# Hybrid layer step: masked attention, gated linear recurrence, spatial gating, output projection

A Trainium2 kernel in Tile, and a series of changes to it. Each change is traced through the code, then its result is given.

The kernel normalises and transposes the tokens into resident `h` tiles, then projects them block by block through weights split into high and low parts, with TensorE accumulating in PSUM. `attention` handles six pairs of heads: `qk_layout` builds the key and query tiles, and `attn_head` computes scores, exponentials on ScalarE, masks on VectorE and the products with the values. `hgrn` runs a chunked recurrence per head with decode steps between heads, `sgu` does the spatial gating, and `out_proj` contracts everything with `w_out`. Attention and recurrence rows pass to the end through the DRAM scratch `y_d`. SBUF tiles share slots by tag (`big` 16, `pq` 5, `s2` 6, `s2b` 2), and tracked dependencies order the engines and the reuse of each slot.

## The inputs

The reference program's inputs, by name, type and shape:

~~~text
x_prompt: float32 [1, 1024, 1024]
x_sample: float32 [8, 1, 1024]
cache_k: float32 [1, 8, 2048, 12, 64]
cache_v: float32 [1, 8, 2048, 12, 64]
state_hgrn: float32 [1, 8, 6, 128, 128]
norm_g: float32 [1, 1024]
w_in: float32 [1, 1024, 7680]
q_norm_g: float32 [1, 768]
k_norm_g: float32 [1, 768]
sgu_ln_g: float32 [1, 512]
sgu_ln_b: float32 [1, 512]
sgu_w: float32 [1, 8, 128, 128]
sgu_b: float32 [1, 8, 128]
hgrn_lb_logits: float32 [1, 768]
hgrn_norm_g: float32 [1, 768]
w_out: float32 [1, 2048, 1024]
~~~

## The kernel

This version passes the check below. Parts that the changes do not touch are left out, as marked.

~~~python
from contextlib import ExitStack
import numpy as np
import concourse.bass as bass
import concourse.tile as tile
from concourse import mybir
F32 = mybir.dt.float32
F32R = mybir.dt.float32r
BF16 = mybir.dt.bfloat16
U8 = mybir.dt.uint8
AF = mybir.ActivationFunctionType
ALU = mybir.AluOpType
AX = mybir.AxisListType
PSUM = bass.MemoryType.PSUM
DRAM = bass.MemoryType.DRAM
P = 128
D = 1024
KD = D // P
S = 1024
NT = S // P
NS = 8
L = S + NS
TC = L // 3
NW = 256
HA = 12
E = 64
CB = 512
HC = 6
EPS = 1e-6
WB = 2048
OFF_Q, OFF_K, OFF_V, OFF_AZ = 0, 768, 1536, 2304
OFF_BU, OFF_BV, OFF_BZ = 3072, 3584, 4096
OFF_CQ, OFF_CF, OFF_CI, OFF_CZ = 4608, 5376, 6144, 6912
LEVELS = (32, 8, 2)
RUNS = ((0, 1, 3), (3, 3, 1), (4, 2, 2))
NEG = -3.0e38
BIG = 3.0e38
LIM = 43.0
N_BIG, N_S2, N_S2B, N_PQ, N_W, N_WL, N_GT, N_RAW, N_E = 16, 6, 2, 5, 4, 4, 2, 6, 3
def _count(d):
    d = np.asarray(d)
    c = ((d >= 0) & (d <= 128)).astype(np.float32)
    c += ((d >= 0) & (d <= 512) & (d % 4 == 0))
    c += ((d >= 0) & (d <= 2048) & (d % 16 == 0))
    return c.astype(np.float32)
def shape_constants():
    i = np.arange(P)
    o = np.arange(NT)
    c = {}
    c["ident"] = np.eye(P, dtype=np.float32)
    tok = 4 * (i % 32) + i // 32
    cm = np.zeros((P, NT, P), np.float32)
    near = _count(P * o[None, :, None] + tok[None, None, :] - i[:, None, None])
    cm[:, 0:5] = near[:, [0, 0, 1, 2, 3]]
    cm[:, 5] = _count(4 * (P + i[None, :] - i[:, None])) * (i[None, :] // 32 + 4 - i[:, None] // 32 > 1)
    c["cmask"] = cm
    cq = _count(P * (NT - 1 - o)[None, :, None] + tok[:, None, None] - i[None, None, :])
    c["nmask"] = np.where(cq > 0, 0.0, NEG).astype(np.float32)
    lm = np.zeros((P, 96 + 192 + 16 + P), np.float32)
    lm[:, 0:96] = i[:, None] // 32 < 1 + np.arange(96) // 32
    for li, w in enumerate(LEVELS[1:]):
        for blk, (k, q) in enumerate(((0, 1), (1, 2), (2, 3), (1, 3), (0, 2), (0, 3))):
            t = (4 * w * np.arange(8 // w)[:, None] + q * w + np.arange(w)[None, :]).reshape(-1)
            o = 96 + 96 * li + 16 * blk
            lm[:, o:o + 16] = np.tile((i[:, None] % 32 // (4 * w) == t // (4 * w)) & (i[:, None] // w % 4 == k), 2)
# ... lines 65 to 75 left out
def hybrid_step(tc, ins, outs, parts=("A", "D", "B", "C", "O"), dbg=None):
# ... lines 77 to 81 left out
    def mm(out, lhsT, rhs, start, stop):
        nc.tensor.matmul(out, lhsT=lhsT, rhs=rhs, start=start, stop=stop)
    with tc.tile_pool(name="const", bufs=1) as cp, tc.tile_pool(name="sb", bufs=1) as sb, \
            tc.tile_pool(name="ps", bufs=1, space=PSUM) as pm:
        def wk(nm, shape=(P, L), dt=F32):
            return sb.tile(list(shape), dt, tag="big", name=nm, bufs=N_BIG)
        def inp(nm, shape=(P, L), dt=F32):
            return sb.tile(list(shape), dt, tag="big", name=nm, bufs=N_BIG)
        def s2(nm, dt=F32, shape=(P, 512)):
            return sb.tile(list(shape), dt, tag="s2", name=nm, bufs=N_S2)
        def ee(nm, shape=(P, 512), dt=F32):
            return sb.tile(list(shape), dt, tag="e", name=nm, bufs=N_E)
        def s2b(nm, dt=F32, shape=(P, 512)):
            return sb.tile(list(shape), dt, tag="s2b", name=nm, bufs=N_S2B)
        def pq(nm, shape=(P, 512), dt=F32):
            return sb.tile(list(shape), dt, tag="pq", name=nm, bufs=N_PQ)
        def small(nm, n, p=P, dt=F32, bufs=2, tag=None):
            return sb.tile([p, n], dt, tag=tag or f"sm{n}", name=nm, bufs=bufs)
        def psum(tag, nm, bufs, n=512):
            return pm.tile([P, n], F32, tag=tag, name=nm, bufs=bufs)
        def p_proj(nm):
            return psum("proj", nm, 2)
        def p_tr(nm):
            return psum("tr", nm, 1)
        def p_st(nm):
            return psum("st", nm, 4)
        def p_pv(nm):
            return psum("pv", nm, 1)
        def p_dk(nm):
            return psum("tr", nm, 1)
        def p_big(nm):
            return psum("st", nm, 4)
        tc.keep_in_program_order(nc.scalar.preload_act_table_set("natural_log_exp_and_others"))
        def gate(dst, ps, nm):
            t = small(nm, TC, tag="gt", bufs=N_GT)
            nc.vector.tensor_scalar(dst, ps, -LIM, None, ALU.max)
            nc.scalar.activation(t, dst, AF.Exp, scale=-1.0)
            nc.scalar.activation(t, t, AF.Ln, bias=1.0)
            nc.scalar.activation(t, t, AF.Exp, scale=-1.0)
            nc.vector.tensor_tensor(dst, dst, t, ALU.mult)
        def rstd(out, ss, scale, tmp, t2):
            nc.vector.tensor_scalar(tmp, ss, scale, EPS, ALU.mult, ALU.add)
            nc.scalar.activation(out, tmp, AF.Ln)
            nc.scalar.activation(out, out, AF.Exp, scale=-0.5)
            nc.vector.tensor_tensor(t2, out, out, ALU.mult)
            nc.vector.scalar_tensor_tensor(tmp, tmp, -0.5, t2, ALU.mult, ALU.mult)
            nc.vector.scalar_tensor_tensor(out, tmp, 1.5, out, ALU.add, ALU.mult)
        ident = cp.tile([P, P], F32, name="ident")
        nc.scalar.dma_start(ident, ins["ident"])
        ones = cp.tile([P, P], F32, name="ones")
        nc.gpsimd.memset(ones, 1.0)
        eps = cp.tile([P, 1], F32, name="eps")
        nc.vector.memset(eps, EPS)
        tiny = cp.tile([P, 1], F32, name="tiny")
        nc.vector.memset(tiny, 1.0e-37)
        ysT = cp.tile([P, 2 * KD, NS], F32, name="ysT")
# ... lines 138 to 140 left out
        def load_w(cols, nm):
            blk = []
            for i in range(KD // 2):
                hi = sb.tile([P, 2, NW], F32R, tag="whi", name=f"wh_{nm}_{i}", bufs=N_W)
                lo = sb.tile([P, 2, NW], F32R, tag="wlo", name=f"wl_{nm}_{i}", bufs=N_WL)
                raw = sb.tile([P, 2, NW], F32, tag="raw", name=f"wr_{nm}_{i}", bufs=N_RAW)
# ... lines 147 to 154 left out
        hs = cp.tile([P, KD, NS], F32, name="hs")
        h_t = [[sb.tile([P, 4, L], F32R, tag="h", name=f"h{w}{j}", bufs=4) for j in range(2)] for w in range(2)]
        def h_sl(w, k, sl):
            return h_t[w][k // 4][:, k % 4, sl]
        g_bc = wk("g_bc", (P, D))
        nc.scalar.dma_start(g_bc, ins["norm_g"].partition_broadcast(P)[:, 0, :])
        for t in (0, NT, *range(1, NT)):
# ... lines 162 to 180 left out
            for j in range(2):
# ... lines 182 to 186 left out
                lo = h_t[1][j][:, :, t * P:t * P + n]
                nc.scalar.copy(hi, ps[:, :, :n])
                nc.vector.tensor_tensor(lo, ps[:, :, :n], hi.bitcast(F32), ALU.subtract)
                if t == NT:
                    nc.vector.tensor_copy(hs[:, 4 * j:4 * j + 4, :], ps[:, :, :n])
        def wsl(blk, k, a, b):
            hi, lo, _ = blk[k // 2]
            return hi[:, k % 2, a:b], lo[:, k % 2, a:b]
        def proj_nat(blk, t, out):
            for k in range(KD):
                whi, wlo = wsl(blk, k, 0, NW)
                sl = slice(t * P, (t + 1) * P)
                mm(out, h_sl(0, k, sl), whi, k == 0, False)
                mm(out, h_sl(0, k, sl), wlo, False, False)
                mm(out, h_sl(1, k, sl), whi, False, k == KD - 1)
        def rows8(ps, K, i0=0, n=None):
            n = n or len(K)
            for i, (rows, w) in enumerate(K, i0):
                g = 32 * (i % 4)
                mm(ps[g:g + NS, :NW], rows, w, i < 4, i >= n - 4)
        def add_groups(dst, ps):
            nc.scalar.copy(dst, ps[32:32 + NS, :NW])
            for g in (64, 96, 0):
                nc.vector.tensor_tensor(dst, ps[g:g + NS, :NW], dst, ALU.add)
        def proj_nat_s(blk, nm):
            ps = p_proj(f"pss_{nm}")
            rows8(ps, [(hs[:, k, :], blk[k // 2][2][:, k % 2, :]) for k in range(KD)])
            dst = small(f"sd_{nm}", NW, NS, tag="sdst")
            add_groups(dst, ps)
            return dst
        def proj_T(blk, a, c, out):
            for k in range(KD):
                whi, wlo = wsl(blk, k, a, a + P)
                sl = slice(c * TC, (c + 1) * TC)
                mm(out, whi, h_sl(0, k, sl), k == 0, False)
                mm(out, whi, h_sl(1, k, sl), False, False)
                mm(out, wlo, h_sl(0, k, sl), False, k == KD - 1)
        new_k, new_v = (outs[n][0, 0].rearrange("s h e -> s (h e)") for n in ("o_kp", "o_vp"))
        masks = sb.tile([P, 2, NT, P], BF16, tag="mask", name="masks", bufs=1)
        cmask, nmask = (masks[:, i].rearrange("p a b -> p (a b)") for i in range(2))
        tc.keep_in_program_order(nc.gpsimd.dma_start(masks[:, 0], ins["cmask"]))
        tc.keep_in_program_order(nc.gpsimd.dma_start(masks[:, 1], ins["nmask"]))
        qkg = cp.tile([P, 2, 6], F32, name="qkg")
        tc.keep_in_program_order(nc.scalar.dma_start(qkg[:, 0, :], ins["q_norm_g"][0].rearrange("(a p) -> p a", p=P)))
        tc.keep_in_program_order(nc.scalar.dma_start(qkg[:, 1, :], ins["k_norm_g"][0].rearrange("(a p) -> p a", p=P)))
        def qk_proj(p, blk=None):
            blk = blk or load_w([(OFF_Q + p * P, P), (OFF_K + p * P, P)], f"qk{p}")
            kg = small(f"kg{p}", P, bufs=1, tag="kg")
            nc.sync.dma_start(kg, ins["k_norm_g"][:, p * P:(p + 1) * P].partition_broadcast(P)[:, 0, :])
            st = proj_nat_s(blk, f"qk{p}")
            nats = [inp(f"nat{p}_{i}", (P, 4, NW)) for i in range(2)]
            for g in range(4):
                ps = p_proj(f"pqk{p}_{g}").rearrange("p (a b) -> p a b", a=2)
                for j in range(2):
                    proj_nat(blk, 2 * g + j, ps[:, j, :])
                sq = pq(f"sq{p}_{g}")
                nc.scalar.activation(sq, ps.rearrange("p a b -> p (a b)"), AF.Square)
                ss = small(f"ss{p}_{g}", 24)
                nc.vector.tensor_reduce(ss[:, 0:8], sq.rearrange("p (a e) -> p a e", e=E), AX.X, ALU.add)
                rstd(ss[:, 8:16], ss[:, 0:8], 1.0 / E, ss[:, 16:24], ss[:, 0:8])
                nat = nats[g // 2][:, 2 * (g % 2):2 * (g % 2) + 2, :]
                nc.vector.tensor_tensor(nat.rearrange("p a (b e) -> p (a b) e", e=E),
                                        ps.rearrange("p a (b e) -> p (a b) e", e=E),
                                        ss[:, 8:16, None].to_broadcast([P, 8, E]), ALU.mult)
                ko = pq(f"ko{p}_{g}", (P, 2, P))
                nc.gpsimd.tensor_tensor(ko, nat[:, :, P:NW], kg[:, None, :].to_broadcast([P, 2, P]), ALU.mult)
                nc.sync.dma_start(new_k[2 * g * P:(2 * g + 2) * P, p * P:(p + 1) * P]
                                  .rearrange("(a q) c -> q a c", q=P), ko)
            if p == 0:
                nc.vector.tensor_scalar_mul(qkg[:, 0, :], qkg[:, 0, :], E ** -0.5)
            gs = pq(f"gs{p}", (NS, 2 * NW))
            nc.scalar.dma_start(gs[:, 0:P], ins["q_norm_g"][:, p * P:(p + 1) * P].partition_broadcast(NS)[:, 0, :])
            nc.scalar.dma_start(gs[:, P:NW], ins["k_norm_g"][:, p * P:(p + 1) * P].partition_broadcast(NS)[:, 0, :])
            nc.vector.tensor_scalar_mul(gs[:, 0:P], gs[:, 0:P], E ** -0.5)
            nc.scalar.activation(gs[:, NW:], st, AF.Square)
            ss = small(f"sss{p}", 24)
            nc.vector.tensor_reduce(ss[0:NS, 0:4], gs[:, NW:].rearrange("p (a e) -> p a e", e=E), AX.X, ALU.add)
            rstd(ss[0:NS, 8:12], ss[0:NS, 0:4], 1.0 / E, ss[0:NS, 16:20], ss[0:NS, 0:4])
            s3 = st.rearrange("p (a e) -> p a e", e=E)
            nc.vector.tensor_tensor(s3, s3, ss[0:NS, 8:12, None].to_broadcast([NS, 4, E]), ALU.mult)
            nc.vector.tensor_tensor(st, st, gs[:, 0:NW], ALU.mult)
            nc.sync.dma_start(qkv_d[0:2, :, p * P:(p + 1) * P].rearrange("a b c -> b a c"),
                              st.rearrange("p (a c) -> p a c", a=2))
            nc.sync.dma_start(s_out("o_ks")[:, p * P:(p + 1) * P], st[:, P:NW])
            return nats
        def s_out(n):
            return outs[n][0, :, 0].rearrange("b h e -> b (h e)")
        VW = 2 * (E + 1)
        def v_proj(sp):
            blk = load_w([(OFF_V + sp * NW, NW)], f"v{sp}")
            st = proj_nat_s(blk, f"v{sp}")
            V = []
            for j in range(2):
                vh = inp(f"vh{sp}_{j}", (P, NT, VW), F32R)
                vl = inp(f"vl{sp}_{j}", (P, NT, P), F32R)
                nc.gpsimd.memset(vh.rearrange("p t (h e) -> p t h e", h=2)[:, :, :, E].bitcast(F32), 1.0)
                V.append((vh, vl))
            for g in range(4):
                ps = p_proj(f"pv{sp}_{g}").rearrange("p (a b) -> p a b", a=2)
                for j in range(2):
                    proj_nat(blk, 2 * g + j, ps[:, j, :])
                vr = pq(f"vr{sp}_{g}", (P, 2, NW))
                nc.scalar.copy(vr, ps)
                nc.sync.dma_start(new_v[2 * g * P:(2 * g + 2) * P, sp * NW:(sp + 1) * NW]
                                  .rearrange("(a q) c -> q a c", q=P), vr)
                if g < 2:
                    nc.sync.dma_start(v_d[2 * g * P:(2 * g + 2) * P, sp * NW:(sp + 1) * NW]
                                      .rearrange("(a q) c -> q a c", q=P), vr)
                for j in range(2):
                    vh, vl = V[j]
                    t2 = slice(2 * g, 2 * g + 2)
                    hi = vh[:, t2, :].rearrange("p a (h e) -> p a h e", h=2)[:, :, :, 0:E]
                    src = vr[:, :, j * P:(j + 1) * P].rearrange("p a (h e) -> p a h e", h=2)
                    nc.scalar.copy(hi, src)
                    nc.gpsimd.tensor_tensor(vl[:, t2, :].rearrange("p a (h e) -> p a h e", h=2), src,
                                            hi.bitcast(F32), ALU.subtract)
            nc.sync.dma_start(qkv_d[2, :, sp * NW:(sp + 1) * NW], st)
            nc.sync.dma_start(s_out("o_vs")[:, sp * NW:(sp + 1) * NW], st)
            return V
        def v_far(p):
            vr = pq(f"vf{p}", (P, 4, P))
            nc.sync.dma_start(vr, v_d[:, p * P:(p + 1) * P].rearrange("(k r) c -> k r c", r=4))
            fh = ee(f"fh{p}", (P, 4, VW), F32R)
            fl = (pq if p % 2 else ee)(f"fl{p}", (P, 4, P), F32R)
            nc.gpsimd.memset(fh.rearrange("p t (h e) -> p t h e", h=2)[:, :, :, E].bitcast(F32), 1.0)
            hi = fh.rearrange("p a (h e) -> p a h e", h=2)[:, :, :, 0:E]
            src = vr.rearrange("p a (h e) -> p a h e", h=2)
            nc.scalar.copy(hi, src)
            nc.gpsimd.tensor_tensor(fl.rearrange("p a (h e) -> p a h e", h=2), src, hi.bitcast(F32), ALU.subtract)
            return fh, fl
        def az_proj(sp):
            blk = load_w([(OFF_AZ + sp * NW, NW)], f"az{sp}")
            Z = [inp(f"az{sp}_{j}") for j in range(2)]
            for j in range(2):
                for c in range(3):
                    ps = p_proj(f"paz{sp}_{j}_{c}")
                    proj_T(blk, j * P, c, ps[:, :TC])
                    gate(Z[j][:, c * TC:(c + 1) * TC], ps[:, :TC], f"azt{sp}_{j}_{c}")
                nc.scalar.copy(ysT[:, 2 * sp + j, :], Z[j][:, S:L])
            return Z
        def qk_layout(p, nats):
            T = {(n, h): wk(f"{n}{p}_{h}", (P if n in ("KK", "QQ") else E + 1, S), F32R)
                 for h in range(2) for n in ("KK", "K1", "QQ", "Q1")}
            for h in range(2):
                nc.sync.dma_start(T["K1", h][E:E + 1, :].bitcast(F32).rearrange("o (a b) -> o a b", b=P),
                                  ones[0:1, None, :].to_broadcast([1, NT, P]))
            for w in (1, 0):
                for half in range(2):
                    ps = p_tr(f"tr{p}_{w}_{half}")
                    for i in range(4):
                        nc.tensor.transpose(ps[:, i * P:(i + 1) * P], nats[half][:, i, (w * P):(w + 1) * P], ident)
                    cs = slice(half * 512, half * 512 + 512)
                    for h in range(2):
                        r = slice(h * E, (h + 1) * E)
                        o = slice((1 - h) * E, (2 - h) * E)
                        g = qkg[r, w, p:p + 1]
                        a = T["KK" if w else "QQ", h]
                        dst = a[o, cs] if w else T["Q1", h][0:E, cs]
                        src, hi, lo = ps[r, :], a[r, cs], dst
                        if not w:
                            src = src.rearrange("p (b i r) -> p b r i", b=4, r=4)
                            hi, lo = (x.rearrange("p (b r i) -> p b r i", b=4, r=4) for x in (hi, lo))
                        nc.scalar.activation(hi, src, AF.Copy, scale=g)
                        for i in range(1 if w else 4):
                            x = (lo, src, hi) if w else [x[:, :, i] for x in (lo, src, hi)]
                            nc.vector.scalar_tensor_tensor(x[0], x[1], g, x[2].bitcast(F32), ALU.mult, ALU.subtract)
                        cp_dst = T["K1", h][0:E, cs] if w else a[o, cs]
                        nc.sync.dma_start(cp_dst.bitcast(F32), a[r, cs].bitcast(F32))
            return [[T[n, h] for n in ("KK", "QQ", "K1", "Q1")] for h in range(2)]
        GROUPS = ([[(0, 0, 4)], [(3, 3, 1), (1, 1, 3)], [(2, 2, 2)]],
                  [[(4, 4, 4)], None, [(7, 7, 1), (5, 5, 3)], [(6, 6, 2), (3, 4, 1)]])
        def attn_head(p, h, tiles, V, F, z):
# ... lines 359 to 361 left out
            for qc in range(2):
                M = small(f"M{p}_{h}_{qc}", 12, tag="M")
# ... lines 364 to 375 left out
                M = M[:, 8:12] if qc else M[:, 0:8:2]
# ... lines 377 to 381 left out
            for qc in range(2):
# ... lines 383 to 385 left out
                for gi, parts in enumerate(groups):
# ... lines 387 to 389 left out
                    if parts is None:
                        for r in range(4):
                            q4 = [x[:, 512:S].rearrange("p (b r i) -> p b r i", b=4, r=4)[:, :, r, :] for x in (QQ, Q1)]
                            prods.append((slice(r * P, (r + 1) * P), slice(r, 512, 4), q4, fh[:, r], fl[:, r],
                                          lambda m, r=r: pv4[0:m, :, r, :]))
                        o = 512
                    else:
                        for kb, q0, nb in parts:
                            qs = slice(q0 * P, (q0 + nb) * P)
                            c0 = (q0 - 4 * qc) * P
                            prods.append((slice(o, o + nb * P), slice(kb * P, (kb + 1) * P), [QQ[:, qs], Q1[:, qs]],
                                          vh[:, kb], vl[:, kb], lambda m, c0=c0, n=nb * P: pv[0:m, c0:c0 + n]))
                            o += nb * P
                    for cols, ks, (qa, qb), _, _, _ in prods:
                        mm(st[:, cols], KK[:, ks], qa, True, False)
                        mm(st[:, cols], K1[:, ks], qb, False, True)
                    plo = s2(f"pl{nm}", F32R)
                    nc.scalar.activation(st[:, :o], st[:, :o], AF.Exp)
                    if parts is None:
                        s3 = st.rearrange("p (r j) -> p r j", r=4)
                        nc.vector.scalar_tensor_tensor(s3, s3, BIG, cmask[:, None, 5 * P:6 * P].to_broadcast([P, 4, P]),
                                                       ALU.min, ALU.mult)
                    elif parts[-1][0] == 3:
                        for c, m in ((0, P), (2 * P, 2 * P)):
                            n = 2 * P - c // 2
                            nc.vector.scalar_tensor_tensor(st[:, c:c + n], st[:, c:c + n], BIG, cmask[:, m:m + n],
                                                           ALU.min, ALU.mult)
                    else:
                        m0 = P if len(parts) == 1 else 0
                        nc.vector.scalar_tensor_tensor(st[:, :o], st[:, :o], BIG, cmask[:, m0:m0 + o], ALU.min, ALU.mult)
                    phi = s2(f"ph{nm}", F32R)
                    nc.scalar.copy(phi[:, :o], st[:, :o])
                    nc.vector.tensor_tensor(plo[:, :o], st[:, :o], phi[:, :o].bitcast(F32), ALU.subtract)
                    for i, (cols, _, _, v, l, out) in enumerate(prods):
                        v1 = v[:, h * (E + 1):(h + 1) * (E + 1)]
                        mm(out(E + 1), v1, phi[:, cols], gi == 0 and i == 0, False)
                        mm(out(E), l[:, h * E:(h + 1) * E], phi[:, cols], False, False)
                        mm(out(E + 1), v1, plo[:, cols], False, gi == len(groups) - 1 and i == len(prods) - 1)
                r = slice(h * E, (h + 1) * E)
                cs = slice(qc * 512, qc * 512 + 512)
                yo, rd = (s2b(f"{n}{p}_{h}_{qc}") for n in ("yo", "rd"))
                dr = yo[E:E + 1, :]
                nc.scalar.copy(yo[0:E, :], pv[0:E, :])
                nc.scalar.activation(dr, pv[E:E + 1, :], AF.Ln)
                nc.scalar.activation(dr, dr, AF.Exp, scale=-1.0)
                pb = p_big(f"pb{p}_{h}_{qc}")
                mm(pb[0:E, :], ones[E:E + 1, 0:E], dr, True, True)
                nc.vector.tensor_tensor(rd[r, :].rearrange("p (b i r) -> p b r i", b=4, r=4),
                                        *(x[0:E, :].rearrange("p (b r i) -> p b r i", b=4, r=4) for x in (yo, pb)), ALU.mult)
                nc.vector.tensor_tensor(z[r, cs], z[r, cs], rd[r, :], ALU.mult)
        def attn_core(p, nats, V, z, tiles=None):
            tiles = tiles or qk_layout(p, nats)
            F = v_far(p)
            for h in range(2):
                attn_head(p, h, tiles[h], V, F, z)
            nc.sync.dma_start(y_d[p * P:(p + 1) * P, :], z[:, :S])
        def attention():
            for sp in range(3):
                n0 = qk_proj(2 * sp, blk_first if sp == 0 else None)
                tiles = qk_layout(2 * sp, n0)
                V = v_proj(sp)
                Z = az_proj(sp)
                attn_core(2 * sp, n0, V[0], Z[0], tiles)
                n1 = qk_proj(2 * sp + 1)
                attn_core(2 * sp + 1, n1, V[1], Z[1])
        U32, U16 = mybir.dt.uint32, mybir.dt.uint16
        osT = cp.tile([P, HC, NS], F32, name="osT")
        zsT = cp.tile([P, HC, NS], F32, name="zsT")
        gn = cp.tile([P, HC], F32, name="gn")
        tc.keep_in_program_order(nc.scalar.dma_start(gn, ins["hgrn_norm_g"][0].rearrange("(h v) -> v h", v=P)))
        lb = cp.tile([P, HC], F32, name="lb")
        lb1 = cp.tile([P, HC], F32, name="lb1")
        tc.keep_in_program_order(nc.scalar.dma_start(lb, ins["hgrn_lb_logits"][0].rearrange("(h v) -> v h", v=P)))
        nc.vector.tensor_tensor(lb, lb, lb, ALU.subtract)
        nc.scalar.activation(lb, lb, AF.Exp)
        nc.vector.reciprocal(lb1, lb)
        nc.vector.tensor_tensor(lb, lb, lb1, ALU.mult)
        nc.vector.tensor_tensor(lb, lb, lb, ALU.subtract)
        nc.vector.tensor_scalar(lb1, lb, 1.0, None, ALU.subtract)
        st_out = outs["o_hp"][0, 0].rearrange("h k v -> k h v")
        st_in = ins["state_hgrn"][0].rearrange("b h k v -> h k b v")
        st_new = outs["o_hs"][0].rearrange("b h k v -> h k b v")
        def c_proj_qf(h):
            blk = load_w([(OFF_CQ + h * P, P), (OFF_CF + h * P, P)], f"cqf{h}")
            f, q, kk = inp(f"f{h}"), inp(f"q{h}"), inp(f"k{h}")
            for j, dst in ((1, kk), (0, q)):
                for c in range(3):
                    ps = p_proj(f"pc{h}_{j}_{c}")
                    proj_T(blk, j * P, c, ps[:, :TC])
                    cs = slice(c * TC, (c + 1) * TC)
                    if j == 0:
                        gate(q[:, cs], ps[:, :TC], f"qt{h}_{c}")
                    else:
                        nc.scalar.activation(kk[:, cs], ps[:, :TC], AF.Exp, scale=-1.0)
                if j == 1:
                    nc.vector.tensor_scalar(kk, kk, 2.0 ** 62, None, ALU.min)
                    nc.scalar.activation(f, kk, AF.Ln, bias=1.0)
                    nc.scalar.activation(f, f, AF.Exp, scale=-1.0)
                    for c in range(3):
                        cs = slice(c * TC, (c + 1) * TC)
                        t = small(f"ft{h}_{c}", TC, tag="gt", bufs=N_GT)
                        nc.vector.scalar_tensor_tensor(t, kk[:, cs], 1.0, f[:, cs], ALU.add, ALU.mult)
                        nc.vector.scalar_tensor_tensor(f[:, cs], t, 2.0, f[:, cs], ALU.subtract, ALU.mult)
            nc.vector.scalar_tensor_tensor(kk, kk, lb1[:, h:h + 1], f, ALU.mult, ALU.mult)
            nc.scalar.activation(f, f, AF.Identity, scale=lb1[:, h:h + 1], bias=lb[:, h:h + 1])
# ... lines 495 to 500 left out
        def c_proj_i(hp):
            blk = load_w([(OFF_CI + hp * NW, NW)], f"ci{hp}")
            st = proj_nat_s(blk, f"ci{hp}")
            nc.sync.dma_start(qkv_d[3, :, hp * NW:(hp + 1) * NW], st)
            V = [inp(f"V{hp}_{j}", (P, NT, P)) for j in range(2)]
            for g in range(4):
                ps = p_proj(f"pi{hp}_{g}").rearrange("p (a b) -> p a b", a=2)
                for j in range(2):
                    proj_nat(blk, 2 * g + j, ps[:, j, :])
                for j in range(2):
                    nc.scalar.copy(V[j][:, 2 * g:2 * g + 2, :], ps[:, :, j * P:(j + 1) * P])
            return V
        def c_proj_z(hp):
            blk = load_w([(OFF_CZ + hp * NW, NW)], f"cz{hp}")
            Z = [inp(f"cz{hp}_{j}") for j in range(2)]
            for j in range(2):
                for c in range(3):
                    ps = p_proj(f"pcz{hp}_{j}_{c}")
                    proj_T(blk, j * P, c, ps[:, :TC])
                    gate(Z[j][:, c * TC:(c + 1) * TC], ps[:, :TC], f"czt{hp}_{j}_{c}")
            for j in range(2):
                nc.scalar.copy(zsT[:, 2 * hp + j, :], Z[j][:, S:L])
            return Z
        def levels(nm, b, q, f, G, H):
            T = []
            for li, w in enumerate(LEVELS):
                n = 64 // w
                t = s2(f"T{nm}_{li}", shape=(P, 640))
                K = t[:, 0:256]
                Q = t[:, 256:640].rearrange("p (b n w) -> p b n w", b=6, w=w)
# ... lines 531 to 547 left out
        def c_head(h, q, f, kk, qw, V, z, At, lmask, dmask):
# ... lines 549 to 564 left out
            for half in range(2):
# ... lines 566 to 575 left out
                for c0 in (0, 2):
# ... lines 577 to 582 left out
                    for c2 in range(2):
                        for r in range(3):
                            ks = slice(32 * r, 32 * r + 32)
                            K, Q = T[0]
# ... lines 587 to 598 left out
                    A, C = At[g0 // 2 % 2]
# ... lines 600 to 609 left out
                    nc.vector.tensor_tensor(A.rearrange("p (c g s) -> p c g s", c=2, s=32), C3[:, :, None, :].to_broadcast([P, 2, 4, 32]),
                                            lmask[:, None, 304:432].rearrange("p c (g s) -> p c g s", s=32).to_broadcast([P, 2, 4, 32]),
                                            ALU.mult)
                    nc.vector.copy_predicated(A3[0:96, :, 32:], lmask[0:96, None, 0:96].bitcast(U16).to_broadcast([96, 2, 96]), l0[0:96])
                    for c2 in range(2):
                        g = g0 + c2
                        ls = slice((c0 + c2) * P, (c0 + c2 + 1) * P)
                        mm(po[:, ls], V[:, g, :], A3[:, c2, :], True, S0 is None)
                        if S0 is not None:
                            mm(po[:, ls], S0, eG[:, g * P:(g + 1) * P], False, True)
                        S1 = small(f"S{h}_{g}", P, tag="S", bufs=2)
                        if S0 is None:
                            nc.vector.tensor_copy(S1, ls2[:, c2, :])
                        else:
                            nc.vector.scalar_tensor_tensor(S1, S0, eL[:, g:g + 1], ls2[:, c2, :], ALU.mult, ALU.add)
                        S0 = S1
                sq = s2b(f"csq{h}_{half}")
                nc.scalar.activation(sq, po, AF.Square)
                nc.vector.scalar_tensor_tensor(z[:, b], po, gn[:, h:h + 1], z[:, b], ALU.mult, ALU.mult)
                pn = p_st(f"pn{h}_{half}")
                mm(pn, ones, sq, True, True)
                nc.scalar.activation(sq, pn, AF.Ln, scale=1.0 / P, bias=eps)
                nc.scalar.activation(pn, sq, AF.Exp, scale=-0.5)
                nc.vector.tensor_tensor(z[:, b], z[:, b], pn, ALU.mult)
            nc.sync.dma_start(st_out[:, h, :], S0)
            nc.sync.dma_start(y_d[(HC + h) * P:(HC + h + 1) * P, :], z[:, :S])
        def to_columns(rows, nm):
            sb_ = pq(f"{nm}s", (P, 2, P))
            nc.scalar.copy(sb_, rows[:, 0:256].rearrange("p (a b) -> p a b", a=2))
            pt = p_tr(nm)
            for i in range(2):
                nc.tensor.transpose(pt[:, i * P:(i + 1) * P], sb_[:, i, :], ident)
            return pt[:, 0:256].rearrange("p (b c) -> p b c", c=32)
        def c_step(h, q, f, kk, qw):
            qs = qw[:, 0:3 * NS].rearrange("p (a b) -> p a b", a=3)
            pd = p_tr(f"pd{h}")
            for b4 in range(2):
                bs = slice(4 * b4, 4 * b4 + 4)
                vb, ss = (pq(f"{n}{h}_{b4}", (P, 4, P)) for n in ("vb", "ss"))
                nc.sync.dma_start(vb, qkv_d[3, bs, h * P:(h + 1) * P].partition_broadcast(P))
                nc.sync.dma_start(ss, st_in[h][:, bs])
                nc.vector.tensor_tensor(vb, vb, qs[:, 2, bs, None].to_broadcast([P, 4, P]), ALU.mult)
                nc.vector.tensor_tensor(ss, ss, qs[:, 1, bs, None].to_broadcast([P, 4, P]), ALU.mult)
                nc.vector.tensor_tensor(ss, ss, vb, ALU.add)
                nc.sync.dma_start(st_new[h][:, bs], ss)
                for b_ in range(4):
                    b = 4 * b4 + b_
                    mm(pd[32 * b_:32 * b_ + 32, b4 * P:(b4 + 1) * P], qw[:, b:b + 32], ss[:, b_, :], True, True)
            nc.scalar.copy(osT[:, h, :], to_columns(pd, f"pdt{h}s")[:, :, 0])
        def hgrn():
            cm = sb.tile([P, 1024], F32, tag="mask", name="cmat", bufs=1)
            lmask, dmask = cm[:, 640:856].bitcast(BF16), cm[:, 856:872].bitcast(BF16)
            nc.gpsimd.dma_start(lmask, ins["lmask"])
            nc.gpsimd.dma_start(dmask, ins["dmask"])
            nc.gpsimd.memset(cm[:, 512:640], 0.0)
            At = [(cm[:, 256 * j:256 * j + 256], cm[:, 512 + 64 * j:576 + 64 * j]) for j in range(2)]
            for hp in range(3):
                V = c_proj_i(hp)
                a = c_proj_qf(2 * hp)
                Z = c_proj_z(hp)
                c_head(2 * hp, *a, V[0], Z[0], At, lmask, dmask)
                c_step(2 * hp, *a)
                decode(2 * hp)
                a = c_proj_qf(2 * hp + 1)
                c_head(2 * hp + 1, *a, V[1], Z[1], At, lmask, dmask)
                c_step(2 * hp + 1, *a)
                decode(2 * hp + 1)
            n = HC * NS
            sq = pq("ssq", (P, n))
            nc.scalar.activation(sq, osT.rearrange("p h b -> p (h b)"), AF.Square)
            pn = p_tr("pns")
            mm(pn[:, :n], ones, sq, True, True)
            nc.scalar.activation(sq, pn[:, :n], AF.Ln, scale=1.0 / P, bias=eps)
            nc.scalar.activation(sq, sq, AF.Exp, scale=-0.5)
            nc.vector.tensor_tensor(osT, osT, sq.rearrange("p (h b) -> p h b", b=NS), ALU.mult)
            nc.vector.tensor_tensor(osT, osT, gn[:, :, None].to_broadcast([P, HC, NS]), ALU.mult)
            nc.vector.tensor_tensor(ysT[:, 10:16, :], osT, zsT, ALU.mult)
        def sgu():
# ... lines 688 to 691 left out
            for j in range(2):
# ... lines 693 to 695 left out
                g4 = slice(4 * j, 4 * j + 4)
                nc.vector.tensor_tensor(wn[:, g4, :], ps, triu[:, None, :].to_broadcast([P, 4, P]), ALU.mult)
            lnw = small("lnw", 8, tag="M").rearrange("p (a c) -> p a c", a=2)
            nc.scalar.dma_start(lnw[:, 0, :], ins["sgu_ln_g"][0].rearrange("(c p) -> p c", p=P))
# ... lines 700 to 754 left out
            U = []
# ... lines 756 to 786 left out
        for nm in ("dcnt",):
            cns[nm] = cp.tile(list(ins[nm].shape), F32, name=nm)
            tc.keep_in_program_order(nc.scalar.dma_start(cns[nm], ins[nm]))
        def decode(p):
            ROWS = ((P, 1920, 1), (96, 1536, 4), (96, 0, 16))
            ch = slice(p * P, (p + 1) * P)
            def dk(nm, shape=(P, 4, P)):
                return pq(nm, shape)
            def rows(cache, new, bb, nm):
                for kind, (n, r0, step) in enumerate(ROWS):
                    t = dk(f"{nm}{p}_{bb}_{kind}")
                    src = cache[0].rearrange("b r h e -> r b (h e)")[r0:r0 + n * step, 4 * bb:4 * bb + 4, ch]
                    nc.sync.dma_start(t[0:n], src[0:n * step:step])
                    if kind == 1:
                        nc.sync.dma_start(t[n:n + 1], new[None, 4 * bb:4 * bb + 4, ch])
                        n += 1
                    yield kind, n, t
# ... lines 804 to 841 left out
        def out_proj(U):
            w_o = ins["w_out"][0].rearrange("(k p) n -> p k n", p=P)
            y_p, y_s = outs["o_yp"][0], outs["o_ys"].rearrange("b o d -> (b o) d")
            KO = 2 * KD
            order = [0, 1, 2, 3, 4, 5, 10, 11, 12, 13, 14, 15, 6, 7, 8, 9]
            def load_wo(nb):
                W = []
                if nb % 2:
                    wh, wl = (sb.tile([P, KO, NW], F32R, tag="h", name=f"wo{n}{nb}", bufs=4) for n in "hl")
                for i in range(8):
# ... lines 852 to 857 left out
                    raw = sb.tile([P, 2, NW], F32, tag="raw", name=f"wro_{nb}_{i}", bufs=N_RAW)
# ... lines 859 to 865 left out
            YT = [s2(f"y{i}", shape=(P, 4, P)) if i < 6 else ee(f"y{i}", (P, 4, P)) for i in range(8)]
# ... lines 867 to 869 left out
            yb = [sb.tile([P, 8, 4, P], F32, tag="h", name=f"yb{j}", bufs=4) for j in range(2)]
# ... lines 871 to 876 left out
            def out_s(nb, ps):
                cs = slice(nb * NW, (nb + 1) * NW)
                xr, xq = (small(f"x{n}{nb}", NW, NS, tag="sdst") for n in "sq")
                nc.sync.dma_start(xr, x_s[:, cs])
                add_groups(xq, ps)
                nc.vector.tensor_tensor(xr, xr, xq, ALU.add)
                nc.sync.dma_start(y_s[:, cs], xr)
            W = W0
            for nb in range(4):
# ... lines 886 to 888 left out
                for t in range(NT):
# ... lines 890 to 893 left out
                    K = []
                    for piece in range(4):
                        yh = sb.tile([P, 4, P], F32R, tag="whi", name=f"yh{nb}_{t}_{piece}", bufs=N_W)
                        yl = sb.tile([P, 4, P], F32R, tag="wlo", name=f"yl{nb}_{t}_{piece}", bufs=N_WL)
# ... lines 898 to 920 left out
                W = Wn
# ... lines 922 to 925 left out
        if "B" in parts:
            U = sgu()
        if "O" in parts:
            out_proj(U)
_INS = ["x_prompt", "x_sample", "cache_k", "cache_v", "state_hgrn", "norm_g", "w_in", "q_norm_g", "k_norm_g",
        "sgu_ln_g", "sgu_ln_b", "sgu_w", "sgu_b", "hgrn_lb_logits", "hgrn_norm_g", "w_out"]
_OUTS = [("o_yp", (1, 1024, 1024)), ("o_ys", (8, 1, 1024)), ("o_kp", (1, 1, 1024, 12, 64)),
         ("o_vp", (1, 1, 1024, 12, 64)), ("o_ks", (1, 8, 1, 12, 64)), ("o_vs", (1, 8, 1, 12, 64)),
         ("o_sgu", (1, 8, 1, 512)), ("o_hp", (1, 1, 6, 128, 128)), ("o_hs", (1, 8, 6, 128, 128))]
def kernel(**inputs):
# ... lines 936 to 941 left out
    ins = {n: nc.dram_tensor(f"in_{n}_dram", a.shape, mybir.dt.from_np(a.dtype), kind="ExternalInput").ap()
           for n, a in data.items()}
    outs = {n: nc.dram_tensor(f"out_{n}_dram", s, F32, kind="ExternalOutput").ap() for n, s in _OUTS}
# ... lines 945 to 949 left out
~~~

## The check

Each version is built for the chip and then run in the instruction-level simulator with its race detector on. The run must end, and the outputs must be finite and agree with the reference within bounds. A version can fail by a data race (a PSUM bank conflict among them), a semaphore race, a deadlock, NaN or inf, wrong values, a read of memory that it has not written, or a refusal by the build. The simulator fills memory that was never written with NaN and refuses most reads of bytes that still belong to an earlier tile. Tile gives a tile its slot at its first write; tiles of one tag take their slots in the order in which the code first writes them, while other ready work may be reordered; a deadlock over slots is found when the kernel is built.

## Change 1, to the kernel above

~~~diff
--- before.py
+++ after.py
@@ -224,7 +224,8 @@
         new_k, new_v = (outs[n][0, 0].rearrange("s h e -> s (h e)") for n in ("o_kp", "o_vp"))
         masks = sb.tile([P, 2, NT, P], BF16, tag="mask", name="masks", bufs=1)
         cmask, nmask = (masks[:, i].rearrange("p a b -> p (a b)") for i in range(2))
-        tc.keep_in_program_order(nc.gpsimd.dma_start(masks[:, 0], ins["cmask"]))
+        sel = masks[:, 0, 6:8].rearrange("p a b -> p (a b)").bitcast(F32)
+        tc.keep_in_program_order(nc.gpsimd.dma_start(masks[:, 0, 0:6], ins["cmask"][:, 0:6]))
         tc.keep_in_program_order(nc.gpsimd.dma_start(masks[:, 1], ins["nmask"]))
         qkg = cp.tile([P, 2, 6], F32, name="qkg")
         tc.keep_in_program_order(nc.scalar.dma_start(qkg[:, 0, :], ins["q_norm_g"][0].rearrange("(a p) -> p a", p=P)))
@@ -427,31 +428,44 @@
                         mm(out(E + 1), v1, plo[:, cols], False, gi == len(groups) - 1 and i == len(prods) - 1)
                 r = slice(h * E, (h + 1) * E)
                 cs = slice(qc * 512, qc * 512 + 512)
-                yo, rd = (s2b(f"{n}{p}_{h}_{qc}") for n in ("yo", "rd"))
-                dr = yo[E:E + 1, :]
-                nc.scalar.copy(yo[0:E, :], pv[0:E, :])
-                nc.scalar.activation(dr, pv[E:E + 1, :], AF.Ln)
-                nc.scalar.activation(dr, dr, AF.Exp, scale=-1.0)
-                pb = p_big(f"pb{p}_{h}_{qc}")
-                mm(pb[0:E, :], ones[E:E + 1, 0:E], dr, True, True)
-                nc.vector.tensor_tensor(rd[r, :].rearrange("p (b i r) -> p b r i", b=4, r=4),
-                                        *(x[0:E, :].rearrange("p (b r i) -> p b r i", b=4, r=4) for x in (yo, pb)), ALU.mult)
-                nc.vector.tensor_tensor(z[r, cs], z[r, cs], rd[r, :], ALU.mult)
+                nc.scalar.copy(den[qc][E + 32 * h:E + 32 * h + 1, :], pv[E:E + 1, :])
+                zv = z[r, cs].rearrange("p (b i r) -> p b r i", b=4, r=4)
+                nc.vector.tensor_tensor(zv, zv, pv4[0:E], ALU.mult)
         def attn_core(p, nats, V, z, tiles=None):
             tiles = tiles or qk_layout(p, nats)
             F = v_far(p)
             for h in range(2):
                 attn_head(p, h, tiles[h], V, F, z)
+            return p, z
+        def normalise(p, z):
+            for qc in range(2):
+                cs = slice(qc * 512, qc * 512 + 512)
+                pb = p_big(f"pb{p}_{qc}")
+                mm(pb, sel, den[qc], True, True)
+                nc.scalar.activation(pb, pb, AF.Ln)
+                nc.scalar.activation(pb, pb, AF.Exp, scale=-1.0)
+                zv = z[:, cs].rearrange("p (b i r) -> p b r i", b=4, r=4)
+                nc.vector.tensor_tensor(zv, zv, pb.rearrange("p (b r i) -> p b r i", b=4, r=4), ALU.mult)
             nc.sync.dma_start(y_d[p * P:(p + 1) * P, :], z[:, :S])
+        den = [s2b(f"den{i}") for i in range(2)]
+        for t in (sel, *den):
+            nc.gpsimd.memset(t, 0.0)
+        for h in range(2):
+            nc.gpsimd.memset(sel[E + 32 * h:E + 32 * h + 1, h * E:(h + 1) * E], 1.0)
         def attention():
+            done = None
             for sp in range(3):
                 n0 = qk_proj(2 * sp, blk_first if sp == 0 else None)
+                if done:
+                    normalise(*done)
                 tiles = qk_layout(2 * sp, n0)
                 V = v_proj(sp)
                 Z = az_proj(sp)
-                attn_core(2 * sp, n0, V[0], Z[0], tiles)
+                done = attn_core(2 * sp, n0, V[0], Z[0], tiles)
                 n1 = qk_proj(2 * sp + 1)
-                attn_core(2 * sp + 1, n1, V[1], Z[1])
+                normalise(*done)
+                done = attn_core(2 * sp + 1, n1, V[1], Z[1])
+            normalise(*done)
         U32, U16 = mybir.dt.uint32, mybir.dt.uint16
         osT = cp.tile([P, HC, NS], F32, name="osT")
         zsT = cp.tile([P, HC, NS], F32, name="zsT")
~~~

Attention's division moves from `attn_head` into a new `normalise`, called after the next `qk_proj`, with the sums kept in two `den` tiles and summed through `sel`, placed in `masks`. Two things are to be checked: whether every read of `cmask` stays within its first six blocks, and whether both `den` tiles keep their `s2b` slots and one pair's sums until `normalise` has read them.

`cmask` counts columns in blocks of P = 128, so the six loaded blocks end at column 768. The masking chain has three branches. `parts is None` reads `5 * P:6 * P`, ending at 768. `parts[-1][0] == 3` reads 128:384 and 256:384. The `else` branch ends at 128 + 512 = 640 at most for one part and at 512 for two. None reaches the columns that `sel` takes.

The memsets of `den` take both `s2b` slots before `attention()` is called, and the diff removes `yo` and `rd`. `csq` belongs to `c_head`, where it is computed after work in `cmat`, so it already stands behind attention: `cmat` needs the single `mask` slot that `masks` holds.

`attn_head` writes row 64 + 32h of `den[qc]`, so the two heads of a pair never share a row. Each `normalise` stands before the next `attn_core`, and the sixth follows the loop. The next pair's `nc.scalar.copy` into `den` must wait for the matmul that reads it. `sel` has ones at rows 64 and 96, for columns 0:64 and 64:128, and zeros elsewhere, so `pb` gives each head its own sums.

Verdict: it passes the check.

Result: the version passed the check.

## Change 2, on top of change 1

~~~diff
--- before.py
+++ after.py
@@ -428,9 +428,16 @@
                         mm(out(E + 1), v1, plo[:, cols], False, gi == len(groups) - 1 and i == len(prods) - 1)
                 r = slice(h * E, (h + 1) * E)
                 cs = slice(qc * 512, qc * 512 + 512)
-                nc.scalar.copy(den[qc][E + 32 * h:E + 32 * h + 1, :], pv[E:E + 1, :])
-                zv = z[r, cs].rearrange("p (b i r) -> p b r i", b=4, r=4)
-                nc.vector.tensor_tensor(zv, zv, pv4[0:E], ALU.mult)
+                yo, rd = (s2b(f"{n}{p}_{h}_{qc}") for n in ("yo", "rd"))
+                dr = yo[E:E + 1, :]
+                nc.scalar.copy(yo[0:E, :], pv[0:E, :])
+                nc.scalar.activation(dr, pv[E:E + 1, :], AF.Ln)
+                nc.scalar.activation(dr, dr, AF.Exp, scale=-1.0)
+                pb = p_big(f"pb{p}_{h}_{qc}")
+                mm(pb[0:E, :], ones[E:E + 1, 0:E], dr, True, True)
+                nc.vector.tensor_tensor(rd[r, :].rearrange("p (b i r) -> p b r i", b=4, r=4),
+                                        *(x[0:E, :].rearrange("p (b r i) -> p b r i", b=4, r=4) for x in (yo, pb)), ALU.mult)
+                nc.vector.tensor_tensor(z[r, cs], z[r, cs], rd[r, :], ALU.mult)
         def attn_core(p, nats, V, z, tiles=None):
             tiles = tiles or qk_layout(p, nats)
             F = v_far(p)
~~~

The end of `attn_head` again divides each head through `yo`, `rd` and `pb`, in place of the copy into `den`, while `normalise` and its calls stay. Two things are to be checked: whether each `den` tile holds positive sums when `normalise` takes `Ln`, and whether `yo` and `rd` can each get an `s2b` slot before the last read of `den`.

In this version the writes to `den` are `nc.gpsimd.memset(t, 0.0)`; the diff removes the copy that put sums in rows 64 and 96. `mm(pb, sel, den[qc], True, True)` would give 0, and `AF.Ln` has no finite value there. So `den` holds no positive sums. That fault needs the kernel to run, while slots are settled at the build.

`s2b` has two slots, and the memsets of `den` take both before `attention()`. They are freed only after the matmuls of the last `normalise`, behind the loop. In pair 0, head 0, `nc.scalar.copy(yo[0:E, :], pv[0:E, :])` is the first write of `yo`, so it waits for one of them.

Those `normalise` matmuls cannot move ahead, although `den` is already zeroed. Their `pb` comes from `p_big`, tag `st`, and tiles of a tag are first written in code order. The `pb` of pair 0, head 0 stands earlier, and `mm(pb[0:E, :], ones[E:E + 1, 0:E], dr, True, True)` writes it from `dr`, a row of `yo`. So `yo` waits for `den`, `den` for a later `pb`, that `pb` for an earlier one, and that one for `yo`.

Verdict: it deadlocks.

Result: the version deadlocked.

~~~text
DeadlockException: Deadlock detected!
Tile dsc1_8297 (needed by I-8298, InstMemset from kernel.py::827) is waiting for a slot of tag 'dsc' of pool 'sb' (bufs=1); all of that tag's slots are held by dsc0_7542.
Tile qs2_8854 (needed by I-8855, InstMemset from kernel.py::517) is waiting for a slot of tag 'qs' of pool 'sb' (bufs=2); all of that tag's slots are held by qs0_6885, qs1_7854.
Tile cmat_6420 (needed by I-6421, InstDMACopy from kernel.py::683) is waiting for a slot of tag 'mask' of pool 'sb' (bufs=1); all of that tag's slots are held by masks_359.
Tile fh2_3249 (needed by I-3251, InstMemset from kernel.py::312) is waiting for a slot of tag 'e' of pool 'sb' (bufs=3); all of that tag's slots are held by fh0_1229, fh1_1996, fl0_1230.
[cut]
~~~

## Change 3, to the kernel above

~~~diff
--- before.py
+++ after.py
@@ -35,7 +35,7 @@
 NEG = -3.0e38
 BIG = 3.0e38
 LIM = 43.0
-N_BIG, N_S2, N_S2B, N_PQ, N_W, N_WL, N_GT, N_RAW, N_E = 16, 6, 2, 5, 4, 4, 2, 6, 3
+N_BIG, N_S2, N_S2B, N_PQ, N_W, N_WL, N_GT, N_RAW, N_E = 16, 3, 2, 5, 4, 4, 2, 6, 3
 def _count(d):
     d = np.asarray(d)
     c = ((d >= 0) & (d <= 128)).astype(np.float32)
@@ -224,7 +224,8 @@
         new_k, new_v = (outs[n][0, 0].rearrange("s h e -> s (h e)") for n in ("o_kp", "o_vp"))
         masks = sb.tile([P, 2, NT, P], BF16, tag="mask", name="masks", bufs=1)
         cmask, nmask = (masks[:, i].rearrange("p a b -> p (a b)") for i in range(2))
-        tc.keep_in_program_order(nc.gpsimd.dma_start(masks[:, 0], ins["cmask"]))
+        sel = masks[:, 0, 6:8].rearrange("p a b -> p (a b)").bitcast(F32)
+        tc.keep_in_program_order(nc.gpsimd.dma_start(masks[:, 0, 0:6], ins["cmask"][:, 0:6]))
         tc.keep_in_program_order(nc.gpsimd.dma_start(masks[:, 1], ins["nmask"]))
         qkg = cp.tile([P, 2, 6], F32, name="qkg")
         tc.keep_in_program_order(nc.scalar.dma_start(qkg[:, 0, :], ins["q_norm_g"][0].rearrange("(a p) -> p a", p=P)))
~~~

`N_S2` goes from 6 to 3, the `cmask` load covers six blocks instead of eight, and `sel` names the other two. Two things are to be checked: whether the `s2` tiles that must be live together, in `attn_head`, `levels` and `YT`, fit in three slots, and whether every slice of `cmask` that is read lies in the six loaded blocks.

In `attn_head` each group takes `plo` and `phi`, two `s2` tiles. `levels` takes one `T` tile per entry of `LEVELS`, three in all. Both fit in three slots. `YT` is built once, before `for nb in range(4)`, and `if i < 6` draws six of its eight tiles from `s2`.

Those tiles are long-lived. `YT` holds 8 × 4 blocks of [P, P] and `yb` 2 × 32, together 96, which is all of `y_d`: 12 row blocks by 8 token blocks. Each `nb` is another 256 output columns and contracts over all `KO` = 16 row blocks, so every pass needs every `y` tile. `y0`, `y1` and `y2` hold the three slots until pass 3. `y3` waits for one of them, and pass 0 cannot finish without `y3`. The `yh` and `yl` pieces of pass 3 come after those of pass 0 in their tags' order, so pass 3 never frees a slot.

The second place holds: the slices of the masking chain end at 768, 384, 640 and 512, and six blocks reach 768. The slots alone stop the build.

Verdict: it deadlocks.

Result: the version deadlocked.

~~~text
DeadlockException: Deadlock detected!
Tile y3_13768 (needed by I-13776, InstDMACopy from kernel.py::869) is waiting for a slot of tag 's2' of pool 'sb' (bufs=3); all of that tag's slots are held by y0_13765, y1_13766, y2_13767.
Tile woh2_4_14552 (needed by I-14556, InstTensorCopy from kernel.py::862) is waiting for a slot of tag 'big' of pool 'sb' (bufs=16); all of that tag's slots are held by u0_0_12881, u0_1_12882, u1_0_13323, u1_1_13324, woh0_0_13781, woh0_2_13791, woh0_4_13801, woh0_6_13811, woh2_0_14532, woh2_2_14542, wol0_0_13782, wol0_2_13792, wol0_4_13802, wol0_6_13812, wol2_0_14533, wol2_2_14543.
[cut]
~~~

## Change 4, to the kernel above

~~~diff
--- before.py
+++ after.py
@@ -648,9 +648,10 @@
                 vb, ss = (pq(f"{n}{h}_{b4}", (P, 4, P)) for n in ("vb", "ss"))
                 nc.sync.dma_start(vb, qkv_d[3, bs, h * P:(h + 1) * P].partition_broadcast(P))
                 nc.sync.dma_start(ss, st_in[h][:, bs])
-                nc.vector.tensor_tensor(vb, vb, qs[:, 2, bs, None].to_broadcast([P, 4, P]), ALU.mult)
-                nc.vector.tensor_tensor(ss, ss, qs[:, 1, bs, None].to_broadcast([P, 4, P]), ALU.mult)
-                nc.vector.tensor_tensor(ss, ss, vb, ALU.add)
+                for b_ in range(4):
+                    b = 4 * b4 + b_
+                    nc.scalar.activation(vb[:, b_], vb[:, b_], AF.Copy, scale=qs[:, 2, b:b + 1])
+                    nc.vector.scalar_tensor_tensor(ss[:, b_], ss[:, b_], qs[:, 1, b:b + 1], vb[:, b_], ALU.mult, ALU.add)
                 nc.sync.dma_start(st_new[h][:, bs], ss)
                 for b_ in range(4):
                     b = 4 * b4 + b_
@@ -662,6 +663,9 @@
             nc.gpsimd.dma_start(lmask, ins["lmask"])
             nc.gpsimd.dma_start(dmask, ins["dmask"])
             nc.gpsimd.memset(cm[:, 512:640], 0.0)
+            rmask = cm[:, 872:1000].bitcast(BF16)
+            nc.gpsimd.memset(rmask, 1.0)
+            nc.gpsimd.memset(rmask.rearrange("p (c s) -> p c s", c=2)[:, :, 0:1], 0.0)
             At = [(cm[:, 256 * j:256 * j + 256], cm[:, 512 + 64 * j:576 + 64 * j]) for j in range(2)]
             for hp in range(3):
                 V = c_proj_i(hp)
~~~

In `c_step` the three broadcast vector operations become a scaled copy and one `scalar_tensor_tensor` per sample, and `hgrn` fills a new `rmask` within `cm`. Two things are to be checked: whether the columns of `qs` taken at `b` belong to the sample in `vb[:, b_]` and `ss[:, b_]`, and whether `rmask` lies clear of `lmask`, `dmask` and `At` in `cm`.

`qs` is `qw[:, 0:3 * NS]` seen as [P, 3, 8], so its last index is the sample. `vb` is loaded from `qkv_d[3, bs, ...]` and `ss` from `st_in[h][:, bs]`, with `bs` starting at `4 * b4`; position `b_` of either is sample `4 * b4 + b_`. The new loop sets `b` to that same number. It scales `vb[:, b_]` by `qs[:, 2, b:b + 1]`, then forms `ss` times `qs[:, 1, b:b + 1]` plus `vb`, the products the three broadcast operations formed. The vector operation reads what ScalarE wrote in `vb[:, b_]`, and that tracked dependency orders them. The Trainium skill's page "ScalarE: Activation LUTs" puts copy in every table set, so `AF.Copy` needs no other set.

In `cm`, of 1024 float32 columns, `At` covers 0:512 and 512:640, `lmask` 640:856 and `dmask` 856:872. `lmask` needs 96 + 192 + 16 + 128 = 432 bfloat16 values, which is exactly 216 columns. `rmask` is 872:1000, starting where `dmask` ends and stopping 24 short of the end. Its second memset clears columns 0 and 128 of its own 256 bfloat16 values, so nothing else in `cm` changes.

Verdict: it passes the check.

Result: the version passed the check.

## Change 5, on top of change 1

~~~diff
--- before.py
+++ after.py
@@ -461,11 +461,9 @@
                 tiles = qk_layout(2 * sp, n0)
                 V = v_proj(sp)
                 Z = az_proj(sp)
-                done = attn_core(2 * sp, n0, V[0], Z[0], tiles)
+                attn_core(2 * sp, n0, V[0], Z[0], tiles)
                 n1 = qk_proj(2 * sp + 1)
-                normalise(*done)
-                done = attn_core(2 * sp + 1, n1, V[1], Z[1])
-            normalise(*done)
+                attn_core(2 * sp + 1, n1, V[1], Z[1])
         U32, U16 = mybir.dt.uint32, mybir.dt.uint16
         osT = cp.tile([P, HC, NS], F32, name="osT")
         zsT = cp.tile([P, HC, NS], F32, name="zsT")
~~~

In `attention`, the result of `attn_core` is no longer assigned to `done`, and the last two calls of `normalise` are removed. Two things are to be checked: whether each head's `z` is divided by its sums in `den` before another pair overwrites them, and whether every attention row of `y_d` is written before a later stage reads it.

In `attention`, `done` starts as `None`, and with both assignments gone it stays so. `if done:` is false in all three trips, and the other two calls of `normalise` are removed, so `normalise` runs zero times. `attn_head` still multiplies `z` by the unnormalised `pv4[0:E]` and copies the sums to `den`. The next pair overwrites rows 64 and 96 unread. No head is ever divided by its sums.

`normalise` also holds `nc.sync.dma_start(y_d[p * P:(p + 1) * P, :], z[:, :S])`. In the version it starts from, that line stores row blocks 0 to 5 of `y_d`, one per pair. The other printed store, in `c_head`, begins at block `HC + h`, which is 6 or more. `attention` returns no `z`, so `y_d` is the only printed way out for those rows.

`out_proj` contracts 16 row blocks, and its `order` begins with 0 to 5, the attention blocks. Its loads from `y_d` therefore fetch memory that was never written, which the simulator holds as NaN. The missing division is met later than this, or not at all, because the undivided `z` never leaves SBUF.

Verdict: it produces NaN or inf.

Result: the version produced NaN or inf.

~~~text
NonfiniteError: y_scr_76 has 65536 nan elements, 100%
~~~
